# A change to a kernel

A Trainium2 kernel in raw Bass. Each change is traced through the code before it is run; then its result is given, and at the end why.

## The inputs

From the reference program:

~~~python
D_MODEL = 1024
BATCH = 1
SEQ = 256
DEPTH = 1
HG_HEADS = 4
HG_KDIM = 128
HG_VDIM = 128
HG_F = HG_HEADS * HG_KDIM
HG_V = HG_HEADS * HG_VDIM
HG_CHUNK = 64
MLA_HEADS = 8
MLA_NOPE = 64
MLA_ROPE = 32
MLA_VDIM = 64
MLA_QK = MLA_NOPE + MLA_ROPE
MLA_Q_RANK = 256
MLA_KV_RANK = 128
ATTN_BLOCK = 128
ROPE_THETA = 10000.0
N_GROUPS = 8
EXPERTS_PER_GROUP = 8
N_EXPERTS = N_GROUPS * EXPERTS_PER_GROUP
TOP_K = 2
D_EXPERT = 256
MOE_BLOCK = 128
PLE_DIM = 256
EPS = 1e-6
IN_WIDTHS = (HG_F, HG_F, HG_F, HG_V, HG_V, MLA_Q_RANK, MLA_KV_RANK, MLA_ROPE, D_MODEL, D_MODEL)
D_IN = HG_F * 3 + HG_V * 2 + MLA_Q_RANK + MLA_KV_RANK + MLA_ROPE + 2 * D_MODEL
GRID_W = 64
CTX_LEN = 256
CONV_W = 1024
CONV_K = 3
N_HEADS = 16
HEAD_DIM = 64
ATTN_W = N_HEADS * HEAD_DIM
WIN_ROWS_MAX = 8
WIN_COLS = 16
ROPE_BASE = 10000.0
N_BRANCH = 2
IN_SIZES = [CONV_W] * 4 + [ATTN_W] * 4 + [D_MODEL] * N_BRANCH
IN_COLS = sum(IN_SIZES)
K_OFF = 4 * CONV_W + ATTN_W
V_END = 4 * CONV_W + 3 * ATTN_W
def setup_inputs(seed=0):
    out = dict(first_inputs(seed))
    for name, value in second_inputs(seed + 1).items():
        if name != "x":
            out[name + "_2"] = value
    return out
def setup_inputs(seed=0):
    import zlib
    import numpy as np
    out = dict(_drawn_inputs(seed))
    spreads = {}
    factors = {'mla_qa_norm': 3.095,
     'mla_kva_norm': 3.132,
     'q_norm': 4.651,
     'k_norm': 4.314,
     'b_rg': 13.382,
     'b_re': 24.449,
     'conv_b_2': 8.0,
     'rpb_2': 31.596,
     'hg_lb': 3.985,
     'ln_ple': 4.85,
     'b_mod_2': 3.412,
     'post_g_2': 3.894}
    for name, (base, spread) in spreads.items():
        noise = np.random.default_rng([zlib.crc32(name.encode()), seed]).standard_normal(out[name].shape)
        drawn = base * np.exp(spread * noise) if base else spread * noise
        out[name] = __import__('jax').numpy.asarray(drawn.astype(out[name].dtype))
    for name, factor in factors.items():
        out[name] = (out[name] * factor).astype(out[name].dtype)
    return out
~~~

## The kernel

This version passes the check below. Parts that the changes do not touch are left out, as marked.

~~~python
from contextlib import ExitStack
import numpy as np
import concourse.bass as bass
from concourse import mybir
F32 = mybir.dt.float32
I32 = mybir.dt.int32
U8 = mybir.dt.uint8
ALU = mybir.AluOpType
ACT = mybir.ActivationFunctionType
AX_X = mybir.AxisListType.X
P = 128
T = 256
TT = T // P
D = 1024
DK = D // P
# ... lines 16 to 18 left out
MH, NOPE, ROPE, VD = 8, 64, 32, 64
QK = NOPE + ROPE
QR, KVR = 256, 128
NG, EPG = 8, 8
FE = 256
SLOT = 64
# ... lines 25 to 34 left out
VEC_ROWS, _at = {}, 0
for _name, _n in (("pre_g_2", 8), ("b_mod_2", 16), ("conv_w_2", 24), ("conv_b_2", 8), ("c_2", 8), ("c_ctx_2", 8),
                  ("ln_mix", 8), ("ln_ple", 8), ("mla_qa_norm", 2), ("mla_kva_norm", 1), ("hg_lb", 16)):
    VEC_ROWS[_name] = (_at, _n)
    _at += _n
NVEC = _at
# ... lines 41 to 46 left out
def constants():
# ... lines 48 to 62 left out
    half = HD // 2
# ... lines 64 to 67 left out
    ang = where * inv.astype(np.float32)[d % 16][:, None]
    put("cosT", np.cos(ang.astype(np.float64)))
    put("sinT", np.sin(ang.astype(np.float64)))
    qc = i % GW
    start = np.clip(qc - WIN // 2, 0, GW - WIN)
    kc = np.arange(T) % GW
    inside = (kc[None, :] >= start[:, None]) & (kc[None, :] < start[:, None] + WIN)
    put("winmask", np.where(inside, 0.0, -1e30))
    put("invfreq", 10000.0 ** (-np.arange(16, dtype=np.float32) / np.float32(16)))
    put("iota_slot", np.arange(P) % SLOT)
    put("rev8", 8 - np.arange(8))
    put("pick2", i[:, None] % 32 == np.arange(2)[None, :])
    put("row0", (i % 32 == 0)[:, None])
    put("round_id", np.arange(ROUNDS))
    m = np.zeros((P, 6, P), np.float32)
# ... lines 83 to 90 left out
def build(nc, a, out):
    with ExitStack() as ctx:
        sems = {}
        def S(name):
            if name not in sems:
                sems[name] = ctx.enter_context(nc.semaphore(name))
            return sems[name]
        def sb(name, shape, dt=F32):
            return ctx.enter_context(nc.sbuf_tensor(name, shape, dt))
        ring = sb("ring", [P, RING, 2048])
        X = sb("X", [P, TT, D])
        HN = sb("HN", [P, TT, D])
# ... lines 103 to 109 stand in the diff
        RB = sb("RB", [P, 72])
        RW = sb("RW", [P, DK, 72])
        LNM = sb("LNM", [P, DK])
        PG = sb("PG", [P, D])
        POSI = sb("POSI", [P, TT], I32)
        SM = sb("SM", [P, 1200])
        RT = sb("RT", [P, 16], I32)
        sm_at = [0]
        def small(*shape):
            n = int(np.prod(shape))
# ... lines 120 to 126 left out
        AR = sb("AR", [P, 25152])
        def area(at, *shape):
            n = int(np.prod(shape))
            assert at + n <= 25152, (at, shape)
            v = AR[:, at:at + n]
            if len(shape) == 2:
                v = v.rearrange("p (a b) -> p a b", a=shape[0])
            if len(shape) == 3:
                v = v.rearrange("p (a b c) -> p a b c", a=shape[0], b=shape[1])
            if len(shape) == 4:
                v = v.rearrange("p (a b c d) -> p a b c d", a=shape[0], b=shape[1], c=shape[2])
            return v
        def const(name):
            at, n = CONST_COLS[name]
            return CST[:, at:at + n]
        def vec(name, k=0, n=1):
            at = VEC_ROWS[name][0] + k
            return VEC[:, at:at + n]
        def over(ap, *shape):
            return ap.to_broadcast([P] + list(shape))
        ident = const("ident")
# ... lines 148 to 155 left out
        M0 = 12288
        CQ = area(M0, TT, QR)
        CK = area(M0 + 512, TT, 160)
        CQT = area(M0 + 832, 2, T)
        CKT = area(M0 + 1344, T)
        KV = area(M0 + 1600, TT, D)
        QKM = area(M0 + 3648, 2, TT, MH * QK)
        QKT = area(M0 + 6720, MH, 512)
        SQ = area(M0 + 6720, 2, TT * MH, QK)
        PR = area(M0 + 10816, 2, TT, T)
        PT = area(M0 + 11840, 2, TT, T)
        FC = area(M0, GH, T)
        BX = area(1024, GH, T)
        DEC = [(area(M0 + 3648, GH * T), area(M0 + 4672, GH * T)), (area(2048, GH * T), area(M0 + 5696, GH * T))]
# ... lines 170 to 175 stand in the diff
        KC = area(1024, DK, T)
        VC = area(M0 + 10816, TT, D)
        PP = area(3072, TT, D)
        PRAW = area(5120, TT, T)
        PTR = area(5632, 2, T)
        CSQ = area(M0 + 6720, TT, D)
        BGT = area(M0 + 10816, D)
        MRW = area(M0 + 11840, 2, 256)
        E0 = 6144
# ... lines 185 to 206 left out
        V2 = area(E0 + 14352, TT, D)
# ... lines 208 to 216 left out
        MODT = small(16, 2)
        CC = small(DK, 32)
        CSG = small(DK, 2)
        ACOL = small(2, DK)
# ... lines 221 to 223 left out
        ss = {n: small(2) for n in ("x", "hm", "ctx", "ple", "two", "y")}
        rs = {n: small(2) for n in ss}
# ... lines 226 to 243 left out
        B = [ctx.enter_context(nc.psum_tensor(f"bank{i}", [P, 512], F32)) for i in range(8)]
# ... lines 245 to 249 left out
        def fill(src, name, feature=True, ncols=256):
# ... lines 251 to 299 left out
        of = {}
# ... lines 301 to 314 left out
        def wait_result(eng, i):
            n, v = ready_sem(i)
            eng.wait_ge(S(n), v)
        bank_no = [2 + n % 2 if r[0] == "gate" else 1 if r[0] == "yconv" else n % 4 for n, r in enumerate(results)]
        def bank_of(i):
            return B[bank_no[i]]
# ... lines 321 to 332 left out
        beside = area(M0 - 2048, MRING - RING + 2, 2048)
# ... lines 334 to 351 left out
            slot_after.append(slot_sum[_s])
        missing = {moe_slot(j): 16 for j in EXTRA}
        CTX_AT = {(0, 3): 0, (1, 1): 1, (1, 3): 2, (2, 1): 3, (2, 3): 4}
        def ctx_slot(n):
            return extra_slot[n % 2].rearrange("p (k n) -> p k n", k=DK)
        def c_slot(f):
            return (C_BASE + f - NA) % RING
        def slot_of(f):
            return f % RING if f < NA else c_slot(f)
# ... lines 361 to 383 stand in the diff
                dst = expert_slot(j, extra)
                arrived = S("arr_extra") if extra else S(f"arr_m{moe_slot(j)}")
                if kind == "down":
                    src = a["w2"][0, bass.ds(g * EPG + e, 1), :, :].rearrange("o (c p) n -> p (o c) n", p=P)
                    sp.dma_start(dst.rearrange("p (c n) -> p c n", c=2), src).then_inc(arrived, 16)
                else:
                    name = ("w1", "w3")[half]
                    src = a[name][0, bass.ds(g * EPG + e, 1), :, :].rearrange("o (p k) n -> p (o k) n", p=P)
                    sp.dma_start(dst.rearrange("p (k n) -> p k n", k=DK), src).then_inc(arrived, 16)
            for j in (4, 5, 0, 1, 2, 3, 12, 13, 14, 6, 7, 8, 9, 10, 11):
                if j in EXTRA or j < MRING - RING:
                    sp.wait_ge(S("merged"), 4)
                else:
                    sp.wait_ge(S("res_a"), last_result[NA - MRING + j] + 1)
                expert_dma(j, 0, extra=j in EXTRA)
            for j in range(MRING + len(EXTRA), NM):
                sp.wait_ge(S("moe_used"), j - MRING + 1)
                expert_dma(j, 0)
            def context_dma(n):
                if n < 2:
                    sp.wait_ge(S("moe_used"), EXTRA[n] + 1)
                else:
                    sp.wait_ge(S("ctx_ps"), n - 1)
                sp.dma_start(ctx_slot(n), CTX[n][0][0]).then_inc(S(f"arr_ctx{n % 2}"), 16)
            sp.wait_ge(S("table"), 1)
            ctx_behind = {(1, 1): 0, (1, 6): 1, (1, 14): 2, (2, 4): 3, (2, 14): 4}
            for r in (1, 2):
                g = sp.value_load(RT[0:1, r + 1:r + 2], min_val=0, max_val=NG - 1)
                for j in range(NM):
                    sp.wait_ge(S("moe_used"), r * NM + j - MRING + 1)
# ... lines 414 to 416 left out
            rounds = sp.value_load(RT[0:1, 0:1], min_val=4, max_val=ROUNDS)
            with sp.Fori(2, rounds - 1) as r:
                g = sp.value_load(RT[0:1, bass.ds(r + 2, 1)], min_val=0, max_val=NG - 1)
                for j in range(NM):
                    sp.wait_ge(S("moe_used"), r * NM + (NM + j - MRING + 1))
                    expert_dma(j, g)
            used = sp.value_load(RT[0:1, 14:15], min_val=4 * NM - RING, max_val=ROUNDS * NM)
            for f in range(NA, NA + NC_):
                if f - NA < RING:
                    sp.wait_ge(S("moe_used"), used + (f - NA + 1))
                else:
                    sp.wait_ge(S("res_c"), last_result[f - RING] - NRA + 1)
                sp.dma_start(slot_view(f), fills[f][0]).then_inc(S(f"arr_a{slot_of(f)}"), 16)
            for t in range(TT):
                for half in range(2):
                    sp.wait_ge(S("final"), 2 * t + half + 1)
                    c = slice(512 * half, 512 * half + 512)
                    sp.dma_start(out[0, t * P:t * P + P, c], HN[:, t, c]).then_inc(S("stored"), 16)
            sp.wait_ge(S("stored"), 16 * TT * 2)
        def wait_slot(pe, f):
            pe.wait_ge(S(f"arr_a{slot_of(f)}"), 16 * sum(slot_of(g) == slot_of(f) for g in range(f + 1)))
        @block.tensor
        def _(pe):
            def wait_bank(i):
# ... lines 441 to 447 stand in the diff
                if c0 == 0 and 0 in parts:
                    wait_slot(pe, f)
                w, bank = slot_view(f), bank_of(i)
# ... lines 451 to 456 stand in the diff
                        else:
                            mm = pe.matmul(bank[:, part * 256:part * 256 + n], act[:, k, part * P:part * P + P],
                                           w[:, k, c0:c0 + n], start=(k == 0), stop=(k == k_n - 1))
                if 1 in parts:
                    mm.then_inc(S(ready_sem(i)[0]), 1)
            def products(name, act):
                for i in of[name]:
                    product(i, act)
            def turn_rows(src, first_bank=4):
                for k in range(DK):
                    for t in range(TT):
                        mm = pe.transpose(B[first_bank + k // 2][:, (k % 2) * T + t * P:(k % 2) * T + t * P + P], src(k, t), ident)
                    if k % 2 == 1:
# ... lines 470 to 485 stand in the diff
                    pe.transpose(B[4][:, c * T + t * P:c * T + t * P + P], CQ[:, t, c * P:c * P + P], ident)
            for t in range(TT):
                mm = pe.transpose(B[5][:, t * P:t * P + P], CK[:, t, 0:P], ident)
            mm.then_inc(S("lat_ps"), 1)
            pe.wait_ge(S("latT"), 1)
            products("uq", CQT)
            products("ukv", CKT.unsqueeze(1))
            pe.wait_ge(S("silu_c"), 1)
            def modulation(i):
# ... lines 495 to 497 left out
                for k in range(DK):
                    g = k % 4
                    mm = pe.matmul(bank_of(i)[32 * g:32 * g + 32, 0:256], CC[:, k, :], w[:, k, :],
                                   start=(k < 4), stop=(k >= 4))
                mm.then_inc(S("res_a"), 1)
            def modulation_sum(u):
                pe.wait_ge(S("emptied_act"), emptied[of["mod"][u]][1])
                row = MRW[:, u % 2, :]
                if u < 8:
                    for part in range(2):
                        mm = pe.matmul(B[7][:, 4 * u + 2 * part:4 * u + 2 * part + 2], row[:, part * P:part * P + P],
                                       const("pick2"), start=True, stop=True)
                else:
                    mm = pe.matmul(B[5 + (u - 8) // 2][:, (u % 2) * 256:(u % 2) * 256 + 256], const("row0"), row,
# ... lines 512 to 514 left out
            for i in range(of["q"][0], of["gate"][0]):
                if results[i][0] == "mod":
                    modulation(i)
                else:
                    product(i, HT)
                if pending is not None:
# ... lines 521 to 524 left out
            def gate_product(n=1):
                for _ in range(n):
                    i, part = gate_halves.pop(0)
                    product(i, HT, parts=(part,))
            pe.wait_ge(S("mod_in"), 1)
            pe.wait_ge(S("normed"), nth("qk", NORMED))
# ... lines 531 to 597 left out
            def turn_context(j, bank):
                if j == 0:
                    pe.wait_ge(S("normed"), nth("ctx", NORMED))
# ... lines 601 to 605 left out
                mm.then_inc(S("turned"), 1)
# ... lines 607 to 624 left out
            pe.wait_ge(S("normed"), nth("o", NORMED))
# ... lines 626 to 636 left out
            pe.wait_ge(S("emptied_dve"), emptied[of["out"][-1]][1])
# ... lines 638 to 642 left out
            pe.wait_ge(S("small_in"), SMALL)
# ... lines 644 to 682 left out
            def moe_round(r, first=False):
# ... lines 684 to 758 left out
                for t in range(TT):
                    for half in range(2):
                        rows = slice(half * SLOT, half * SLOT + SLOT)
# ... lines 762 to 766 left out
            pe.wait_ge(S("normed"), nth("hm", NORMED))
# ... lines 768 to 784 left out
            pe.wait_ge(S("normed"), nth("two", NORMED))
# ... lines 786 to 827 left out
            conv_out = [(i, part) for i in of["yconv"] for part in range(2)]
            scores2(0)
            for u in range(H2):
                if u + 1 < H2:
                    scores2(u + 1)
                if u % 2 == 0:
                    i, part = conv_out[u // 2]
                    product(i, YA, parts=(part,))
                elif u >= 3:
                    values2(u // 2 - 1)
                for n in (2 * u, 2 * u + 1):
# ... lines 839 to 841 left out
                    for kt in range(4):
                        mm = pe.transpose(B[6 + n % 2][:, kt * P:kt * P + P], PR2[:, n % 4, kt * P:kt * P + P], ident)
# ... lines 844 to 846 left out
            products("yattn", HT)
            pe.wait_ge(S("merged2"), 4)
            for t in range(TT):
                for n, i in enumerate(of["wo"]):
                    _, f, _, _, _ = results[i]
                    if t == 0:
                        wait_slot(pe, f)
                    for k in range(DK):
                        mm = pe.matmul(B[4 * t + n][:, 0:256], GA[:, k, t * P:t * P + P], slot_view(f)[:, k, :],
                                       start=(k == 0), stop=(k == DK - 1))
                    mm.then_inc(S("wo_ps"), 1)
        @block.scalar
        def _(act):
            def sumsq(src, tag):
                for t in range(TT):
                    ins = nc.scalar.activation(HN[:, t, :], src[:, t, :], ACT.Square, accum_out=ss[tag][:, t:t + 1])
                ins.then_inc(S("sumsq"), 1)
            def turned(tag, done, gain, dst=HT):
                for k in range(4, 8):
                    if k % 2 == 0:
# ... lines 867 to 891 stand in the diff
            act.dma_start(POSI[:], a["positions"].rearrange("o (t p) -> p (o t)", p=P),
                          allow_slow_non_contiguous=True).then_inc(S("small_in"), 16)
            act.dma_start(MSF, a["masks"].rearrange("p a b -> p (a b)"))\
               .then_inc(S("masks_in"), 16)
            act.dma_start(RB[:, 0:8], a["b_rg"][0].partition_broadcast(P)).then_inc(S("small_in"), 16)
            act.dma_start(RB[:, 8:72], a["b_re"][0].partition_broadcast(P)).then_inc(S("small_in"), 16)
            act.dma_start(RW[:, :, 0:8], a["w_rg"][0].rearrange("(p k) n -> p k n", p=P)).then_inc(S("small_in"), 16)
            act.dma_start(RW[:, :, 8:72], a["w_re"][0].rearrange("(p k) n -> p k n", p=P)).then_inc(S("small_in"), 16)
            act.dma_start(LNM[:], a["ln_moe"][0].rearrange("(p k) -> p k", p=P)).then_inc(S("small_in"), 16)
            act.dma_start(PG[:], a["post_g_2"][0].partition_broadcast(P)).then_inc(S("small_in"), 16)
            act.dma_start(BGT[:], a["b_mod_2"][0, 2048:3072].partition_broadcast(P)).then_inc(S("small_in"), 16)
            act.dma_start(HN[:], a["ctx_2"][0].rearrange("(t p) d -> p t d", p=P)).then_inc(S("ctx_in"), 16)
            act.wait_ge(S("cc"), 1)
            nc.scalar.activation(CSG, CC[:, :, 0:2], ACT.Sigmoid).then_inc(S("sig_c"), 1)
            act.wait_ge(S("emptied_dve"), emptied[of["ckv"][0]][1])
            for t in range(TT):
                nc.scalar.activation(CQT[:, t, :], CQ[:, t, :], ACT.Square, accum_out=SSL[:, t:t + 1])
            for t in range(TT):
                ins = nc.scalar.activation(CKT[:, t * P:t * P + P], CK[:, t, 0:P], ACT.Square, accum_out=SSL[:, 2 + t:3 + t])
            ins.then_inc(S("sumsq"), 1)
# ... lines 912 to 914 left out
            for n, i in enumerate(of["f"]):
                wait_result(act, i)
                nc.scalar.activation(SF[:, 2 * n:2 * n + 2, :].rearrange("p a t -> p (a t)"), bank_of(i)[:, :],
                                     ACT.Sigmoid).then_inc(S("emptied_act"), 1)
            act.wait_ge(S("ctx_in"), 16)
            for t in range(TT):
                ins = nc.scalar.activation(CSQ[:, t, :], HN[:, t, :], ACT.Square, accum_out=ss["ctx"][:, t:t + 1])
            ins.then_inc(S("sumsq"), 1)
            for n, i in enumerate(of["ukv"]):
                wait_result(act, i)
                nc.scalar.activation(KV[:, :, 256 * n:256 * n + 256], bank_of(i)[:, :].rearrange("p (t c) -> p t c", t=TT),
                                     ACT.Copy).then_inc(S("emptied_act"), 1)
# ... lines 927 to 929 left out
            for i in range(of["q"][0], of["gate"][0]):
# ... lines 931 to 936 left out
                elif name == "v":
                    nc.scalar.activation(V[:, :, 256 * n:256 * n + 256], bank_of(i)[:, :].rearrange("p (t c) -> p t c", t=TT),
                                         ACT.Copy).then_inc(S("emptied_act"), 1)
# ... lines 940 to 942 left out
                else:
                    if n >= 2:
                        act.wait_ge(S("mod_sum"), n - 1)
                    nc.scalar.activation(MRW[:, n % 2, :], bank_of(i)[:, 0:256], ACT.Copy).then_inc(S("emptied_act"), 1)
                if i == of["mod"][3]:
                    act.wait_ge(S("sumsq"), nth("ctx"))
                    act.wait_ge(S("emptied_dve"), emptied[of["uq"][-1]][1])
                    nc.scalar.activation(SQ[:, 0], QKM[:, 0].rearrange("p t (h d) -> p (t h) d", h=MH), ACT.Square)
                    act.wait_ge(S("km"), 1)
                    nc.scalar.activation(SQ[:, 1], QKM[:, 1].rearrange("p t (h d) -> p (t h) d", h=MH), ACT.Square)\
                      .then_inc(S("sumsq"), 1)
            act.wait_ge(S("fgate"), 1)
            nc.scalar.activation(SF[:, :, :], SF[:, :, :], ACT.Ln).then_inc(S("logf"), 1)
            for h in range(0, MH, 2):
                act.wait_ge(S("qkT_ps"), h + 1)
                nc.scalar.activation(QKT[0:QK, h, :], B[4 + h % 4][0:QK, :], ACT.Copy).then_inc(S("qkT_even"), 1)
            scale = QK ** -0.5
            def context_turned(j):
                act.wait_ge(S("turned"), 4 * nth("ctx", TURNS) - 3 + j)
                for k in (2 * j, 2 * j + 1):
                    nc.scalar.activation(HT[:, k, :], B[6 + j % 2][:, (k % 2) * T:(k % 2) * T + T], ACT.Identity,
                                         scale=ACOL[:, 1, k:k + 1], bias=MODT[:, k, 1:2]).then_inc(S("cT"), 1)
# ... lines 965 to 982 left out
            def gla_exp(n):
                for part in range(2):
                    act.wait_ge(S("gla_dec"), 2 * n + part + 1)
                    nc.scalar.activation(DEC[n % 2][part], DEC[n % 2][part], ACT.Exp).then_inc(S("gla_exp"), 1)
# ... lines 987 to 1013 left out
            nc.scalar.activation(OSQ, OO.rearrange("p t h v -> p (t h) v"), ACT.Square).then_inc(S("sumsq"), 1)
# ... lines 1015 to 1024 left out
            act.wait_ge(S("normed"), nth("o", NORMED))
            act.dma_start(PRAW[:], a["p"][0, 0].rearrange("(t p) d -> p t d", p=P)).then_inc(S("p_in"), 16)
            act.wait_ge(S("emptied_dve"), emptied[of["out"][-1]][1])
            sumsq(X, "hm")
            act.wait_ge(S("small_in"), SMALL)
            turned("hm", "rT_act", lambda k: LNM[:, k:k + 1], RHT)
            act.wait_ge(S("pT_ps"), 1)
            nc.scalar.activation(PTR.rearrange("p a t -> p (a t)"), B[6][:, :], ACT.Copy).then_inc(S("pT"), 1)
            def embedding(n):
                i = of["pp"][n]
                wait_result(act, i)
                nc.scalar.activation(PP[:, :, 256 * n:256 * n + 256], bank_of(i)[:, :].rearrange("p (t c) -> p t c", t=TT),
                                     ACT.Copy).then_inc(S("emptied_act"), 1)
# ... lines 1038 to 1040 left out
            context_keys(0, bank_of(of["kc"][0])).then_inc(S("emptied_act"), 1)
# ... lines 1042 to 1046 left out
            def moe_round(r):
# ... lines 1048 to 1054 left out
                nc.scalar.activation(STR, B[2][:, 0:T], ACT.Copy).then_inc(S("str"), 1)
# ... lines 1056 to 1064 left out
                nc.scalar.activation(YY, B[5][:, :], ACT.Copy).then_inc(S("yy"), 1)
# ... lines 1066 to 1080 left out
            def square_two(n):
                act.wait_ge(S("ple_x"), n + 1)
                for t in range(TT):
                    ins = nc.scalar.activation(HN[:, t, 256 * n:256 * n + 256], X[:, t, 256 * n:256 * n + 256], ACT.Square,
                                               accum_out=SS2[:, t, n:n + 1])
                return ins
            act.wait_ge(S("sumsq"), nth("ple"))
            for n, i in enumerate(of["ple"]):
# ... lines 1089 to 1091 left out
                if n == 0:
                    act.wait_ge(S("rms"), nth("ple"))
                for t in range(TT):
                    ins = nc.scalar.activation(SG[:, n % 2, t, :], bank_of(i)[:, t * 256:t * 256 + 256], ACT.Sigmoid,
                                               scale=rs["ple"][:, t:t + 1])
# ... lines 1097 to 1099 left out
            square_two(3).then_inc(S("sumsq"), 1)
            for n, i in enumerate(of["vc"]):
                wait_result(act, i)
                context_values(2 + n, bank_of(i)).then_inc(S("emptied_act"), 1)
# ... lines 1104 to 1116 left out
            for n, i in enumerate(of["c"]):
                wait_result(act, i)
                nc.scalar.activation(UC[:, 2 * n:2 * n + 2, 1:T + 1], bank_of(i)[:, :].rearrange("p (a t) -> p a t", a=2),
                                     ACT.Copy).then_inc(S("emptied_act"), 1)
            for m, i in enumerate(of["q2"] + of["k2"]):
# ... lines 1122 to 1124 left out
                nc.scalar.activation(RAW[:, m % 2, :], bank_of(i)[:, :], ACT.Copy).then_inc(S("emptied_act"), 1)
            act.wait_ge(S("conv"), 8)
            for n, i in enumerate(of["v2"]):
                wait_result(act, i)
                nc.scalar.activation(V2[:, :, 256 * n:256 * n + 256], bank_of(i)[:, :].rearrange("p (t c) -> p t c", t=TT),
                                     ACT.Copy).then_inc(S("emptied_act"), 1)
            act.wait_ge(S("roped"), 8)
            def exp2(n):
                act.wait_ge(S("na_nmax"), n + 1)
                nc.scalar.activation(PR2[:, n % 4, :], PR2[:, n % 4, :], ACT.Exp, scale=-1.0, bias=NMX2[:, n % 4:n % 4 + 1],
                                     accum_out=SUM2[:, n % 4:n % 4 + 1]).then_inc(S("na_p"), 1)
            def turned_weights(n):
# ... lines 1137 to 1141 left out
                nc.scalar.activation(turned2(c, e)[:, :, t * P:t * P + P],
                                     B[6 + n % 2][:, :].rearrange("p (k q) -> p k q", k=4), ACT.Copy).then_inc(S("na_pt"), 1)
# ... lines 1144 to 1149 left out
            for t in range(TT):
                for n in range(4):
                    act.wait_ge(S("y_gain"), 4 * t + n + 1)
                    nc.scalar.activation(HN[:, t, 256 * n:256 * n + 256], B[4 * t + n][:, 0:256], ACT.Square,
                                         accum_out=SSY[:, t, n:n + 1]).then_inc(S("y_sq"), 1)
# ... lines 1155 to 1172 left out
        def _(pool):
            def power(dst, src, n, tag):
                pool.wait_ge(S("mean_sq"), nth(tag))
                nc.gpsimd.tensor_tensor(dst, src, NHALF[:, 0:n], ALU.pow).then_inc(S("rms"), 1)
# ... lines 1177 to 1181 left out
            for t in range(TT):
                dst = QKM[:, 1, t].rearrange("p (h d) -> p h d", h=MH)
                if t == 0:
                    pool.wait_ge(S("emptied_act"), emptied[of["ukv"][-1]][1])
                    pool.wait_ge(S("emptied_dve"), emptied[of["ckv"][0]][1])
# ... lines 1187 to 1195 left out
            pool.wait_ge(S("sumsq"), nth("qk"))
            pool.wait_ge(S("rms"), nth("qk"))
            pool.wait_ge(S("small_in"), SMALL)
# ... lines 1199 to 1202 left out
            for n, lv in enumerate(LEVELS[:-1]):
# ... lines 1204 to 1208 left out
                if isinstance(lv, int):
# ... lines 1210 to 1217 left out
                    ks = halves(dk)
# ... lines 1219 to 1223 left out
                    nc.gpsimd.tensor_tensor(ks[1], br, b_edge, ALU.subtract).then_inc(S("gla_dec"), 1)
# ... lines 1225 to 1237 left out
            pool.wait_ge(S("rms"), nth("hm"))
# ... lines 1239 to 1242 left out
            ins.then_inc(S("normed"), 1)
# ... lines 1244 to 1252 left out
            for n in range(H2 * TT):
                pool.wait_ge(S(f"bt{n % 4}"), 16 * (n // 4 + 1))
                bm = BM[:, n % 4, T:2 * T]
                nc.gpsimd.tensor_tensor(bm, bm, const("winmask"), ALU.add).then_inc(S("bm"), 1)
# ... lines 1257 to 1259 left out
            for t in range(TT):
                pool.wait_ge(S("y_ms"), t + 1)
                nc.gpsimd.tensor_tensor(rs["y"][:, t:t + 1], ss["y"][:, t:t + 1], NHALF[:, 0:1], ALU.pow).then_inc(S("y_rms"), 1)
        @block.vector
        def _(dve):
# ... lines 1265 to 1270 left out
            def mean_sq(tag, n):
                v = ss[tag]
                dve.wait_ge(S("sumsq"), nth(tag))
                V_.tensor_scalar(v, v, 1.0 / n, EPS, ALU.mult, ALU.add).then_inc(S("mean_sq"), 1)
            def normalize(src, tag, dst=None):
                mean_sq(tag, D)
                dve.wait_ge(S("rms"), nth(tag))
                for t in range(TT):
                    o = HN[:, t, :] if dst is None else dst(t)
                    i_ = src[:, t, :] if dst is None else src[:, t, :].rearrange("p (q k) -> p k q", k=DK)
                    ins = V_.tensor_scalar(o, i_, rs[tag][:, t:t + 1], None, ALU.mult)
                ins.then_inc(S("normed"), 1)
            def turned(tag, done, gain, ks=range(4), bias=None, first_bank=4, dst=HT):
                for k in ks:
                    if k % 2 == 0:
                        dve.wait_ge(S("turned"), 4 * nth(tag, TURNS) - 3 + k // 2)
                    src = B[first_bank + k // 2][:, (k % 2) * T:(k % 2) * T + T]
                    if bias is None:
                        V_.tensor_scalar(dst[:, k, :], src, gain(k), None, ALU.mult).then_inc(S(done), 1)
                    else:
# ... lines 1291 to 1300 stand in the diff
            V_.tensor_tensor(LBF.rearrange("p (d r) -> p d r", d=2), l0, l1, ALU.subtract).then_inc(S("lbd"), 1)
            V_.tensor_tensor(LBR.rearrange("p (d r) -> p d r", d=2), l1, l0, ALU.subtract).then_inc(S("lbd"), 1)
# ... lines 1303 to 1315 stand in the diff
            dve.wait_ge(S("rms"), nth("lat"))
            for t in range(TT):
                V_.tensor_scalar(CQ[:, t, :], CQ[:, t, :], RSL[:, t:t + 1], None, ALU.mult)
                ins = V_.tensor_scalar(CK[:, t, 0:P], CK[:, t, 0:P], RSL[:, 2 + t:3 + t], None, ALU.mult)
            ins.then_inc(S("normed"), 1)
            def silu_result(dst, i, sem, n):
                wait_result(dve, i)
                dve.wait_ge(S(sem), n)
                V_.tensor_tensor(dst, dst, bank_of(i)[:, :] if len(dst.shape) == 2 else tiles(i), ALU.mult)\
                  .then_inc(S("emptied_dve"), 1)
# ... lines 1326 to 1329 left out
            for c in range(2):
                V_.tensor_scalar(CQT[:, c, :], B[4][:, c * T:c * T + T], vec("mla_qa_norm", c), None, ALU.mult)
            V_.tensor_scalar(CKT, B[5][:, 0:T], vec("mla_kva_norm"), None, ALU.mult).then_inc(S("latT"), 1)
            for n, i in enumerate(of["uq"]):
                wait_result(dve, i)
                V_.tensor_copy(QKM[:, 0, :, 256 * n:256 * n + 256], tiles(i)).then_inc(S("emptied_dve"), 1)
            dve.wait_ge(S("small_in"), SMALL)
# ... lines 1337 to 1339 left out
            for t in range(TT):
                ins = V_.tensor_scalar(ANG[:, t, :], const("invfreq"), POSF[:, t:t + 1], None, ALU.mult)
            link(ins)
            magic = 1.5 * 2 ** 23
            link(V_.tensor_scalar(KQ, ANG, 1.0 / (2 * np.pi), magic, ALU.mult, ALU.add))
            link(V_.tensor_scalar(KQ, KQ, magic, None, ALU.subtract))
            c1 = 6.28125
            c2 = float(np.float32(2 * np.pi - c1))
            c3 = float(2 * np.pi - c1 - np.float64(np.float32(c2)))
# ... lines 1349 to 1354 left out
            V_.tensor_scalar(KQ, KQ, -1.0, float(np.pi / 2), ALU.mult, ALU.add).then_inc(S("ang"), 1)
# ... lines 1356 to 1358 left out
            dve.wait_ge(S("rms"), nth("ctx"))
            for t in range(TT):
                ins = V_.tensor_scalar(HN[:, t, :], HN[:, t, :], rs["ctx"][:, t:t + 1], None, ALU.mult)
            ins.then_inc(S("normed"), 1)
# ... lines 1363 to 1369 left out
            dve.wait_ge(S("sumsq"), nth("qk"))
            link(V_.tensor_reduce(SSH, SQ.rearrange("p s a d -> p (s a) d"), AX_X, ALU.add))
            V_.tensor_scalar(SSH, SSH, 1.0 / QK, EPS, ALU.mult, ALU.add).then_inc(S("mean_sq"), 1)
            dve.wait_ge(S("rms"), nth("qk"))
            dve.wait_ge(S("small_in"), SMALL)
            dve.wait_ge(S("sincos"), 1)
            norm_rope(V_, link, 0, M_TMP_Q).then_inc(S("normed"), 1)
            dve.wait_ge(S("normed"), nth("qk", NORMED))
# ... lines 1378 to 1398 left out
            scale = QK ** -0.5
            def mla_max(h):
# ... lines 1401 to 1404 left out
                V_.tensor_scalar(NMX[:, h % 2, :], MX[:, h % 2, :], -scale, None, ALU.mult).then_inc(S("mla_nmax"), 1)
# ... lines 1406 to 1408 left out
            def gate_sums(h):
                V_.tensor_tensor_scan(FC[:, h, :], const("ones"), SF[:, h, :], 0.0, ALU.mult, ALU.add).then_inc(S("fsum"), 1)
                dve.wait_ge(S("fsum"), h + 1)
                V_.memset(BX[:, h, 0:1], 0.0)
                return V_.tensor_tensor_scan(BX[:, h, 1:T], const("ones")[:, 0:T - 1], SF[:, GH + h, 0:T - 1], 0.0,
                                             ALU.mult, ALU.add)
# ... lines 1415 to 1451 left out
            for h in range(MH):
# ... lines 1453 to 1461 left out
                V_.tensor_tensor(OM[:, :, h * VD:h * VD + VD], B[h % 2][:, 0:TT * VD].rearrange("p (t v) -> p t v", t=TT),
                                 over(RSM[:, h % 2, :].unsqueeze(2), TT, VD), ALU.mult).then_inc(S("mla_o"), 1)
# ... lines 1464 to 1474 left out
            dve.wait_ge(S("sumsq"), nth("o"))
            link(V_.tensor_reduce(SSO, OSQ, AX_X, ALU.add))
            V_.tensor_scalar(SSO, SSO, 1.0 / GK, EPS, ALU.mult, ALU.add).then_inc(S("mean_sq"), 1)
            dve.wait_ge(S("rms"), nth("o"))
            dve.wait_ge(S("small_in"), SMALL)
# ... lines 1480 to 1483 left out
            V_.tensor_tensor(oo2, oo2, OG.rearrange("p t c -> p (t c)"), ALU.mult).then_inc(S("normed"), 1)
# ... lines 1485 to 1487 left out
            for n, i in enumerate(of["yb"]):
                wait_result(dve, i)
                V_.tensor_tensor(pair(8, n), pair(8, n), bank_of(i)[:, :], ALU.mult).then_inc(S("emptied_dve"), 1)
            dve.wait_ge(S("gate_sig"), 1)
            for n, i in enumerate(of["ya"]):
                wait_result(dve, i)
                V_.tensor_tensor(pair(0, n), pair(0, n), bank_of(i)[:, :], ALU.mult).then_inc(S("emptied_dve"), 1)
                dve.wait_ge(S("emptied_dve"), emptied[i][1])
                V_.tensor_tensor(pair(0, n), pair(0, n), pair(8, n), ALU.add).then_inc(S("merged"), 1)
            for n, i in enumerate(of["out"]):
                wait_result(dve, i)
                xs = X[:, :, 256 * n:256 * n + 256]
                V_.tensor_tensor(xs, xs, tiles(i), ALU.add).then_inc(S("emptied_dve"), 1)
            mean_sq("hm", D)
            dve.wait_ge(S("small_in"), SMALL)
            turned("hm", "rT_dve", lambda k: LNM[:, k:k + 1], dst=RHT)
            dve.wait_ge(S("logits_ps"), 1)
            dve.wait_ge(S("small_in"), SMALL)
            dve.wait_ge(S("rms"), nth("hm"))
            for t in range(TT):
                ins = V_.scalar_tensor_tensor(out=LGT[:, t, :], in0=B[4][:, 72 * t:72 * t + 72], scalar=rs["hm"][:, t:t + 1],
                                              in1=RB[:], op0=ALU.mult, op1=ALU.add)
# ... lines 1510 to 1519 left out
            V_.tensor_tensor(GEXP, g, over(GMX.unsqueeze(2), TT, 8), ALU.subtract).then_inc(S("gdiff"), 1)
# ... lines 1521 to 1547 left out
            link(V_.tensor_tensor_scan(ENDS, const("ones")[:, 0:8], NR, 0.0, ALU.mult, ALU.add))
# ... lines 1549 to 1568 left out
            def moe_round(r):
# ... lines 1570 to 1574 left out
                for e in range(2):
                    rows = slice(e * SLOT, e * SLOT + SLOT)
# ... lines 1577 to 1615 left out
            dve.wait_ge(S("sumsq"), nth("two"))
            link(V_.tensor_reduce(ss["two"], SS2, AX_X, ALU.add))
# ... lines 1618 to 1623 left out
            def two(tile, n):
# ... lines 1625 to 1627 left out
            for n, i in enumerate(of["b"]):
                wait_result(dve, i)
                dve.wait_ge(S("emptied_dve"), emptied[of["za"][n]][1])
                V_.tensor_tensor(two(YA, n), two(YA, n), bank_of(i)[:, :], ALU.mult).then_inc(S("emptied_dve"), 1)
            for n, i in enumerate(of["xin"]):
# ... lines 1633 to 1635 left out
                V_.tensor_tensor(u, u, bank_of(i)[:, :].rearrange("p (a t) -> p a t", a=2), ALU.mult)\
                  .then_inc(S("emptied_dve"), 1)
            dve.wait_ge(S("emptied_dve"), emptied[of["xin"][-1]][1])
            def conv_chunk(k):
                cv = V2[:, k % 2, 0:T]
                link(V_.tensor_scalar(cv, UC[:, k, 0:T], vec("conv_w_2", k), vec("conv_b_2", k), ALU.mult, ALU.add))
                link(V_.scalar_tensor_tensor(out=cv, in0=UC[:, k, 1:T + 1], scalar=vec("conv_w_2", 8 + k), in1=cv,
                                             op0=ALU.mult, op1=ALU.add))
                link(V_.scalar_tensor_tensor(out=cv, in0=UC[:, k, 2:T + 2], scalar=vec("conv_w_2", 16 + k), in1=cv,
                                             op0=ALU.mult, op1=ALU.add))
                return V_.tensor_tensor(YA[:, k, :], YA[:, k, :], cv, ALU.mult)
            for m in range(8):
                conv_chunk(m).then_inc(S("conv"), 1)
                s = 1.0 if m >= 4 else HD ** -0.5
                dst = two(QT2 if m < 4 else KT2, m % 4)
# ... lines 1651 to 1658 left out
                if m >= 4:
                    V_.tensor_tensor(dst, dst, RTM[:, m % 2, :], ALU.add).then_inc(S("roped"), 1)
                else:
                    link(V_.tensor_tensor(dst, dst, RTM[:, m % 2, :], ALU.add))
                    V_.tensor_scalar(dst, dst, s, None, ALU.mult).then_inc(S("roped"), 1)
            def conv_gate(n):
                i = of["yconv"][n]
                wait_result(dve, i)
                V_.tensor_tensor(two(GA, n), two(GA, n), bank_of(i)[:, :], ALU.mult).then_inc(S("emptied_dve"), 1)
# ... lines 1668 to 1679 left out
            def na_out(c):
                dve.wait_ge(S("na_pv"), c + 1)
                V_.tensor_tensor(HT[:, c, :], B[0][:, 0:T], ZB[:, c, :], ALU.mult).then_inc(S("na_o"), 1)
# ... lines 1683 to 1698 left out
            for n, i in enumerate(of["yattn"]):
                wait_result(dve, i)
                V_.tensor_tensor(two(GB, n), two(GB, n), bank_of(i)[:, :], ALU.mult).then_inc(S("emptied_dve"), 1)
                dve.wait_ge(S("emptied_dve"), emptied[i][1])
                V_.tensor_tensor(two(GA, n), two(GA, n), two(GB, n), ALU.add).then_inc(S("merged2"), 1)
# ... lines 1704 to 1707 left out
            def out_norm(t):
                dve.wait_ge(S("y_sq"), 4 * t + 4)
                link(V_.tensor_reduce(ss["y"][:, t:t + 1], SSY[:, t, :], AX_X, ALU.add))
                V_.tensor_scalar(ss["y"][:, t:t + 1], ss["y"][:, t:t + 1], 1.0 / D, EPS, ALU.mult, ALU.add)\
                  .then_inc(S("y_ms"), 1)
            def out_final(t, half):
                dve.wait_ge(S("y_gain"), 4 * t + 2 * half + 2)
                dve.wait_ge(S("y_rms"), t + 1)
                c = slice(512 * half, 512 * half + 512)
                V_.scalar_tensor_tensor(out=HN[:, t, c], in0=YF[:, t, c], scalar=rs["y"][:, t:t + 1], in1=X[:, t, c],
# ... lines 1718 to 1722 left out
            for half in range(2):
                out_final(0, half)
# ... lines 1725 to 1727 left out
            for half in range(2):
                out_final(1, half)
_NAMES = ["x", "p", "positions", "ln_mix", "w_in", "hg_lb", "hg_onorm", "w_oA", "mla_qa_norm", "mla_kva_norm", "w_uq",
          "w_ukv", "q_norm", "k_norm", "w_oB", "w_out", "ln_moe", "w_rg", "b_rg", "w_re", "b_re", "w1", "w3", "w2",
          "ln_ple", "w_ple_gate", "w_ple_proj", "c_2", "ctx_2", "c_ctx_2", "w_mod_2", "b_mod_2", "pre_g_2", "post_g_2",
          "w_in_2", "conv_w_2", "conv_b_2", "w_out_conv_2", "w_out_attn_2", "w_o_2"]
def kernel(**inputs):
    import concourse.bacc as bacc
    from concourse.bass_utils import run_bass_kernel_spmd
    nc = bacc.Bacc("TRN2", target_bir_lowering=False, num_devices=1)
    arrays = {n: np.ascontiguousarray(inputs[n]) for n in _NAMES}
    rpb = np.asarray(inputs["rpb_2"])[0]
    q, key = np.arange(T)[:, None], np.arange(T)[None, :]
    dr = key // GW - q // GW + 7
    dc = key % GW - q % GW + WIN - 1
    held = (dc >= 0) & (dc < 2 * WIN - 1)
# ... lines 1744 to 1749 stand in the diff
        a[n] = nc.dram_tensor("in_" + n, v.shape, mybir.dt.from_np(v.dtype), kind="ExternalInput").ap()
    out = nc.dram_tensor("out", (1, T, D), F32, kind="ExternalOutput").ap()
    build(nc, a, out)
    r = run_bass_kernel_spmd(nc, [maps], core_ids=[0])
    return r.results[0]["out"]
~~~

## The check

Each version is built for the chip and then run in the instruction-level simulator with its race detector on. The run must end, and the outputs must be finite and agree with the reference within bounds. A version can fail by a data race, a semaphore race, a deadlock, NaN or inf, wrong values, a read of memory that it has not written, or a refusal by the build. The simulator fills memory that was never written with NaN and refuses most reads of bytes that still belong to an earlier tile.

## Change 1, to the kernel above

~~~diff
--- before.py
+++ after.py
@@ -103,7 +103,6 @@
         HT = sb("HT", [P, DK, T])
         CST = sb("CST", [P, NCONST])
         MSK = sb("MSK", [P, 6, P], U8)
-        VROW = sb("VROW", [P, P])
         VEC = sb("VEC", [P, NVEC])
         QKN = sb("QKN", [P, 2, QK])
         ONB = sb("ONB", [P, GK])
@@ -170,6 +169,8 @@
         AD = area(M0 + 6720, 2, GH, P)
         AXX = area(M0 + 7744, 2, GH, P)
         OO = area(M0 + 8768, TT, GH, GK)
+        XT = area(M0 + 6720, DK, T)
+        DG = area(M0 + 8768, TT, P)
         OSQ = area(M0, TT * GH, GK)
         OTG = area(M0 + 2048, GH, T)
         OTM = area(M0 + 3072, GH, T)
@@ -361,23 +362,26 @@
         def slot_view(f):
             _, k, n = fills[f]
             return ring[:, slot_of(f), 0:k * n].rearrange("p (k n) -> p k n", k=k)
-        EARLY, SMALL = 16 * 12, 16 * 11
+        EARLY, SMALL = 16, 16 * 11
         NORMS = ["x", "lat", "ctx", "qk", "o", "hm", "ple", "two", "y"]
-        NORMED = [n for n in NORMS if n not in ("ple", "y")]
-        TURNS = ["x", "ctx", "hm", "ple", "two"]
+        NORMED = [n for n in NORMS if n not in ("x", "ple", "y")]
+        TURNS = ["ctx", "hm", "ple", "two"]
         def nth(tag, seq=NORMS):
             return seq.index(tag) + 1
         block = ctx.enter_context(nc.Block())
         @block.sync
         def _(sp):
-            for t in range(TT):
-                sp.dma_start(X[:, t, :], a["x"][0, t * P:t * P + P, :]).then_inc(S(f"x_in{t}"), 16)
-            sp.dma_start(CST[:], a["consts"]).then_inc(S("early_in"), 16)
+            for half in range(2):
+                ks = slice(4 * half, 4 * half + 4)
+                sp.dma_start(XT[:, ks, :], a["xT"][:, ks, :]).then_inc(S(f"x_in{half}"), 16)
             def stream_a():
                 for f in range(NA):
                     if f >= RING:
                         sp.wait_ge(S("res_a"), last_result[f - RING] + 1)
                     sp.dma_start(slot_view(f), fills[f][0]).then_inc(S(f"arr_a{slot_of(f)}"), 16)
+                    if f == 0:
+                        sp.dma_start(X[:], a["x"][0].rearrange("(t p) d -> p t d", p=P)).then_inc(S("xrow_in"), 16)
+                        sp.dma_start(CST[:], a["consts"]).then_inc(S("early_in"), 16)
             stream_a()
             def expert_dma(j, g, extra=False):
                 kind, e, half = moe_order[j]
@@ -441,7 +445,7 @@
                 if bank_before(i) is not None:
                     e, n = emptied[bank_before(i)]
                     pe.wait_ge(S("emptied_" + e), n)
-            def product(i, act, first=None, parts=(0, 1)):
+            def product(i, act, first=None, parts=(0, 1), ahead=None):
                 name, f, c0, feature, n = results[i]
                 if first is None and 0 in parts:
                     wait_bank(i)
@@ -451,6 +455,8 @@
                 k_n = fills[f][1]
                 for part in parts:
                     for k in range(k_n):
+                        if ahead is not None and part == 0:
+                            ahead(k)
                         if feature:
                             mm = pe.matmul(bank[:, part * T:part * T + T], w[:, k, c0 + part * P:c0 + part * P + P],
                                            act[:, k, :], start=(k == 0), stop=(k == k_n - 1))
@@ -470,16 +476,17 @@
                         mm.then_inc(S("turned"), 1)
             def cols(tile):
                 return lambda k, t: tile[:, t, k * P:k * P + P]
-            pe.wait_ge(S("early_in"), EARLY)
-            pe.wait_ge(S("early_in"), EARLY)
-            pe.transpose(B[0][:, 0:NVEC], VROW[0:NVEC, :], ident[0:NVEC, 0:NVEC]).then_inc(S("vec_ps"), 1)
-            pe.wait_ge(S("normed"), nth("x", NORMED))
-            turn_rows(cols(HN))
-            pe.wait_ge(S("hT_dve"), 4)
-            pe.wait_ge(S("hT_act"), 4)
-            products("cq", HT)
-            products("ckv", HT)
-            products("f", HT)
+            for name in ("cq", "ckv"):
+                for i in of[name]:
+                    product(i, XT, ahead=(lambda k: pe.wait_ge(S("hT_dve" if k < 4 else "hT_act"), k % 4 + 1))
+                            if name == "cq" else None)
+            pe.wait_ge(S("diag"), 1)
+            for t in range(TT):
+                mm = pe.matmul(B[7][:, t * P:t * P + P], const("ones")[:, 0:P], DG[:, t, :], start=True, stop=True)
+            mm.then_inc(S("vec_ps"), 1)
+            for i in of["f"]:
+                product(i, HT, ahead=(lambda k: pe.wait_ge(S("vec"), k // 2 + 1) if k % 2 == 0 else None)
+                        if i == of["f"][0] else None)
             pe.wait_ge(S("normed"), nth("lat", NORMED))
             for c in range(2):
                 for t in range(TT):
@@ -867,25 +874,13 @@
                         act.wait_ge(S("turned"), 4 * nth(tag, TURNS) - 3 + k // 2)
                     nc.scalar.activation(dst[:, k, :], B[4 + k // 2][:, (k % 2) * T:(k % 2) * T + T], ACT.Copy,
                                          scale=gain(k)).then_inc(S(done), 1)
-            for name, (row, n) in VEC_ROWS.items():
-                v = a[name]
-                if name == "b_mod_2":
-                    src = v[0, 0:2048].rearrange("(r p) -> r p", p=P)
-                elif name == "conv_w_2":
-                    src = v[0].rearrange("k (r p) -> (k r) p", p=P)
-                elif name == "hg_lb":
-                    src = v.rearrange("d j (r p) -> (d j r) p", p=P)
-                elif name == "c_ctx_2":
-                    src = v.rearrange("(r p) -> r p", p=P)
-                else:
-                    src = v[0].rearrange("(r p) -> r p", p=P)
-                act.dma_start(VROW[row:row + n, :], src).then_inc(S("early_in"), 16)
-            for t in range(TT):
-                act.wait_ge(S(f"x_in{t}"), 16)
-                ins = nc.scalar.activation(HN[:, t, :], X[:, t, :], ACT.Square, accum_out=ss["x"][:, t:t + 1])
-            ins.then_inc(S("sumsq"), 1)
-            act.wait_ge(S("vec"), 1)
-            turned("x", "hT_act", lambda k: vec("ln_mix", k))
+            act.dma_start(VEC[:], a["vecs"]).then_inc(S("vec_in"), 16)
+            act.wait_ge(S("vec_in"), 16)
+            act.wait_ge(S("x_in1"), 16)
+            for k in range(4, 8):
+                nc.scalar.activation(XT[:, k, :], XT[:, k, :], ACT.Copy, scale=vec("ln_mix", k)).then_inc(S("hT_act"), 1)
+            act.wait_ge(S("xrow_in"), 16)
+            sumsq(X, "x")
             act.dma_start(QKN[:, 0, :], a["q_norm"][0].partition_broadcast(P)).then_inc(S("small_in"), 16)
             act.dma_start(QKN[:, 1, :], a["k_norm"][0].partition_broadcast(P)).then_inc(S("small_in"), 16)
             act.dma_start(ONB[:], a["hg_onorm"][0].partition_broadcast(P)).then_inc(S("small_in"), 16)
@@ -1291,10 +1286,10 @@
                         V_.tensor_scalar(HT[:, k, :], src, gain(k), bias(k), ALU.mult, ALU.add).then_inc(S(done), 1)
             def tiles(i):
                 return bank_of(i)[:, :].rearrange("p (t c) -> p t c", t=TT)
-            normalize(X, "x")
-            dve.wait_ge(S("vec_ps"), 1)
-            V_.tensor_copy(VEC[:], B[0][:, 0:NVEC]).then_inc(S("vec"), 1)
-            dve.wait_ge(S("vec"), 1)
+            dve.wait_ge(S("vec_in"), 16)
+            dve.wait_ge(S("x_in0"), 16)
+            for k in range(4):
+                V_.tensor_scalar(XT[:, k, :], XT[:, k, :], vec("ln_mix", k), None, ALU.mult).then_inc(S("hT_dve"), 1)
             at = VEC_ROWS["hg_lb"][0]
             lbv = VEC[:, at:at + 16].rearrange("p (d j r) -> p d j r", d=2, j=2)
             l0, l1 = lbv[:, :, 0, :], lbv[:, :, 1, :]
@@ -1303,13 +1298,23 @@
             link(V_.memset(CC, 0.0))
             V_.tensor_copy(CC[:, :, 0], vec("c_2", 0, 8))
             V_.tensor_copy(CC[:, :, 1], vec("c_ctx_2", 0, 8)).then_inc(S("cc"), 1)
-            turned("x", "hT_dve", lambda k: vec("ln_mix", k))
-            i = of["cq"][0]
-            wait_result(dve, i)
-            V_.tensor_copy(CQ[:, :, :], tiles(i)).then_inc(S("emptied_dve"), 1)
-            i = of["ckv"][0]
-            wait_result(dve, i)
-            V_.tensor_copy(CK[:, :, :], tiles(i)[:, :, 0:160]).then_inc(S("emptied_dve"), 1)
+            mean_sq("x", D)
+            dve.wait_ge(S("rms"), nth("x"))
+            dve.wait_ge(S("early_in"), EARLY)
+            for t in range(TT):
+                ins = V_.tensor_scalar(DG[:, t, :], ident, rs["x"][:, t:t + 1], None, ALU.mult)
+            ins.then_inc(S("diag"), 1)
+            for i, dst, n in ((of["cq"][0], CQ, 256), (of["ckv"][0], CK, 160)):
+                wait_result(dve, i)
+                for t in range(TT):
+                    ins = V_.tensor_scalar(dst[:, t, :], bank_of(i)[:, t * 256:t * 256 + n], rs["x"][:, t:t + 1], None,
+                                           ALU.mult)
+                ins.then_inc(S("emptied_dve"), 1)
+            dve.wait_ge(S("vec_ps"), 1)
+            dve.wait_ge(S("hT_act"), 4)
+            for k in range(0, DK, 2):
+                V_.tensor_tensor(HT[:, k:k + 2, :], XT[:, k:k + 2, :], over(B[7][:, 0:T].unsqueeze(1), 2, T), ALU.mult)\
+                  .then_inc(S("vec"), 1)
             dve.wait_ge(S("sumsq"), nth("lat"))
             V_.tensor_scalar(SSL[:, 0:2], SSL[:, 0:2], 1.0 / QR, EPS, ALU.mult, ALU.add)
             V_.tensor_scalar(SSL[:, 2:4], SSL[:, 2:4], 1.0 / KVR, EPS, ALU.mult, ALU.add).then_inc(S("mean_sq"), 1)
@@ -1744,6 +1749,11 @@
     table = np.where(held[None], rpb[:, dr, np.clip(dc, 0, 2 * WIN - 2)], np.zeros((), rpb.dtype))
     arrays["bias"] = table
     arrays["consts"], arrays["masks"] = constants()
+    arrays["xT"] = arrays["x"][0].T.reshape(DK, P, T).transpose(1, 0, 2)
+    rows = {n: arrays[n].reshape(-1, P) for n in VEC_ROWS}
+    arrays["vecs"] = np.concatenate([rows[n][:VEC_ROWS[n][1]] for n in VEC_ROWS]).T
+    for n in ("xT", "vecs"):
+        arrays[n] = np.ascontiguousarray(arrays[n])
     a, maps = {}, {}
     for n, v in arrays.items():
         maps["in_" + n] = v
~~~

### Trace

1. Hunks in order.
 - VROW is dropped; XT (M0+6720, 2048 wide) and DG (M0+8768, 256 wide) are new views of AR.
 - EARLY falls to 16, and "x" leaves NORMED and TURNS.
 - `sp` loads XT in two halves (x_in0, x_in1), and X (xrow_in) and CST (early_in) after fill 0.
 - `product` gains `ahead`. PE runs cq and ckv from XT, then a ones-by-DG matmul into B[7], then f from HT.
 - `act` loads VEC, scales XT chunks 4 to 7, then runs `sumsq(X, "x")`, which writes HN.
 - DVE scales XT chunks 0 to 3, builds DG, scales CQ and CK on eviction, and fills HT.
 - The host makes xT and vecs.

2. Host layout. xT is x.T (1024, 256) reshaped to (8, 128, 256) and transposed to (128, 8, 256), so feature k*128+p sits at [p, k]. That is what the old transposes of HN produced. For vecs, rows of 128 are concatenated in VEC_ROWS order, with b_mod_2 cut to 16 rows and conv_w_2 giving 24. The transpose gives [P, NVEC], so the columns agree with `vec`.

3. Is the algebra kept? cq and ckv use x times ln_mix, and each output partition is a token, so `rs["x"][:, t:t + 1]` is the right scalar at eviction. For f, out[m, n] of ones.T @ DG is the sum over k of DG[k, n] = rs[n], on every partition. HT = XT * rs over tokens follows. The two matmuls into B[7] both use start=True at columns 0..127 and 128..255. By the Trainium skill on PSUM, the second clears bits and not data, so the first half survives.

4. XT ordering. DVE waits vec_in and x_in0 and writes chunks 0..3, hT_dve 1..4. `act` waits vec_in and x_in1 and writes 4..7, hT_act 1..4. PE `ahead` at k=0 waits hT_dve 1, at k=3 hT_dve 4, at k=4 hT_act 1, at k=7 hT_act 4, all in part 0. Part 1 and ckv follow on the same queue. DVE's HT multiply waits hT_act 4 and vec_ps, and its own XT writes are covered because vec_ps follows PE's hT_dve waits. Each new read has a wait.

5. CST. PE no longer waits early_in itself. DVE waits early_in 16 before reading `ident`, then increments diag; PE waits diag before reading `ones`. Later transposes on PE inherit this, so the removed waits are replaced.

6. B[7] and HT. PE f waits vec 1 at k=0, 2 at k=2, 3 at k=4, 4 at k=6. After the first f product DVE has finished reading B[7] and XT. `modulation_sum` writes B[7] later on PE. The multiply takes one PSUM input and one SBUF input, which VectorE may do.

7. Aliases of XT and DG. CSQ covers M0+6720..8768. `act` writes it only after `wait_result` on every f, which implies vec 4, so XT is dead. SQ reaches M0+9792 and covers DG, but its write sits in the `of["mod"][3]` branch, past the f results. CQ, CK and KV end at M0+3648, and QKM ends at M0+6720. No overlap is live.

8. Counts. nth("lat", NORMED) becomes 1 and DVE no longer increments normed for x. Turned for ctx starts at 4*1-3 = 1, matching the removal of `turn_rows(cols(HN))`. sumsq and rms still count x as 1, since `mean_sq("x", D)` and the "x" sumsq remain. Pool's call for x is in left-out lines; NORMS keeps it first. No cycle appears: diag needs sumsq, which needs xrow_in, and that load is issued after fill 0 with no wait.

9. X. The row load now serves only `sumsq` and the later residual. `act` waits xrow_in 16, and DVE's first X access follows through sumsq.

10. HN. Removed from `act` is `turned("x", "hT_act", ...)`, which waited `turned` up to 4. Those waits covered DVE's normalized HN, PE's transposes of it and, through sumsq, `act`'s own squares. The new run on `act` is `sumsq(X, "x")`, whose loop issues `nc.scalar.activation(HN[:, t, :], src[:, t, :], ACT.Square, ...)` for t=0 and t=1, with a sumsq increment on the second. Next come DMA starts for QKN, ONB, POSI, MSF, RB, RW, LNM, PG and BGT, then `act.dma_start(HN[:], a["ctx_2"]...)` incrementing ctx_in.

11. Does anything order the two squares before that DMA's write of the same HN bytes? Between them stand only DMA starts. The next wait, `act.wait_ge(S("cc"), 1)`, comes after the HN load, and it would not cover sumsq anyway. The lines from POSI to the HN load are all printed, and none waits.

12. Does being on one queue order them? The square is an engine instruction, while the load is issued by the sequencer and moved by the DMA engines. The Trainium skill on PSUM states that the sequencer waits only for earlier instructions to be dispatched to the engine, not to complete. ScalarE's FIFO orders its own activations but says nothing for a DMA's writes. Each square of 1024 elements takes about 1 µs, and the queue is 8 deep, so the sequencer may run ahead. The several DMA starts give delay, not order.

13. Would the overlap matter? Square results landing over ctx rows would spoil the context, which is later squared into CSQ and normalized. The load covers both t tiles, so the two writes conflict on all 2048 columns. ctx_in tells a reader that the load landed, but does not order the earlier square against it.

14. Weighing. Values, shapes, counts and XT lifetimes hold. The fault is the unordered write-after-write on HN between `sumsq(X, "x")` and the ctx_2 load, exposed by removing the `turned` waits. It does not depend on unlucky timing for a detector that follows semaphores. The remaining doubt is whether the simulator treats a DMA as ordered after earlier activations of its issuing engine. The forecast is a data race on HN.

Verdict before the run: it fails with a data race (chance of passing: 24 in 100).

### Result

The version failed with a data race.

~~~text
RaceCondition: Single-core race (core 0)
WRITE(HN) without proper synchronization with prior op WRITE(HN) which is Activation instruction #6, but this WRITE is only synchronized with Activation instructions through #0. The current op is SDMA packets on HWDGE queue of Activation (qActDynamicHW) engines 0,1,2,3,4,5,6,7,8,9,10,11,12,13,14,15 (#13 on engine 0).
Prior Instruction I-4070 : ACT Activation wait:S[xrow_in]>=16 out=[dt.float32@HN_set:[[2048, 128], [1, 1024]], dt.float32@SM_set+368:[[1200, 128], [1, 1]]] in=[dt.float32@X_set:[[2048, 128], [1, 1024]], 0, 1, 0] func=ActivationFunctionType.Square 
Current Instruction I-4084 : ACT DMACopy out=[dt.float32@HN_set:[[2048, 128], [1024, 2], [1, 1024]]] in=[dt.float32@in_ctx_2_set:[[1024, 128], [131072, 2], [1, 1024]]] queue=qActDynamicHW mode=Copy oob_is_err=True cce_op=AluOpType.bypass single_packet=False ant_dge_precooked=True  update:S[ctx_in]+=16
~~~

## Trying a fix

Steps 10 to 14 found this fault. Activation instruction #6 (I-4070), the `t=0` square of `sumsq(X, "x")`, and the `ctx_2` load I-4084 both write HN. A repair can hold the load until both squares complete; their `sumsq` increment marks that.

~~~diff
--- before.py
+++ after.py
@@ -896,4 +896,5 @@
             act.dma_start(PG[:], a["post_g_2"][0].partition_broadcast(P)).then_inc(S("small_in"), 16)
             act.dma_start(BGT[:], a["b_mod_2"][0, 2048:3072].partition_broadcast(P)).then_inc(S("small_in"), 16)
+            act.wait_ge(S("sumsq"), nth("x"))
             act.dma_start(HN[:], a["ctx_2"][0].rearrange("(t p) d -> p t d", p=P)).then_inc(S("ctx_in"), 16)
             act.wait_ge(S("cc"), 1)
~~~

The second square raises `sumsq` to 1, which is `nth("x")`, and activations complete in order, so the wait covers both HN writes. It depends only on activations issued earlier on the same queue, so it adds no cycle, and the next `sumsq` increment follows it. No count or space changes. The remaining risk is a second fault in left-out users of `vec`, VEC or HN, or in the new values; the printed lines show none. Chance of passing: 84 in 100.

The patched version passed the check.

The run confirms that waiting for `sumsq` at `nth("x")` before the `ctx_2` load removes the race, and the check found no second fault; the patched version was not run on a chip. The patch cures the fault and keeps the whole change. It gives up the overlap of this load's issue, and of what `act` issues after it, with the two squares. The try's remark on left-out users of `vec`, VEC and HN was an open risk, not a guess at their content.

## Why change 1 failed

The message and the Trainium skill on PSUM give the rule: the sequencer waits for earlier instructions to be dispatched, not completed, so ScalarE's FIFO does not order a DMA's writes. Before the change `act.wait_ge(S("vec"), 1)` and the `turned` waits protected the load, since `normalize(X, "x")` had waited for `sumsq`. On a chip a late square could overwrite context rows; twelve DMA starts in between give delay, not order (not run on a chip).

The trace in hindsight. Steps 10 to 12 decided it, and they hold. Step 10 left out the removed `act.wait_ge(S("vec"), 1)`, which covered the squares too. The recounts hold: XT 2048, DG 256, SQ to M0+9792, KV to M0+3648, `vec` waits 1 to 4. Step 14's doubt is settled: the checker does not order a DMA after its issuer's earlier activations. The patched version's pass agrees with steps 2 to 9 in the simulator. Step 8 leaned on Pool lines left out.

To carry over. When a change removes waits from an engine that also starts DMAs, list each DMA start after them and check that that engine's own earlier instructions are not still writing or reading its destination, nor still writing its source, scratch outputs included.
